# A change to a kernel

A Trainium2 kernel in Tile. Each change is traced through the code before it is run; then its result is given, and at the end why.

## The inputs

From the reference program:

~~~python
D_MODEL = 1024
BATCH = 1
SEQ = 1024
DEPTH = 1
SSM_D_INNER = D_MODEL
SSM_HEAD_DIM = 64
SSM_HEADS = SSM_D_INNER // SSM_HEAD_DIM
SSM_GROUPS = 4
SSM_D_STATE = 128
SSM_CONV = 4
SSM_CHUNK = 128
SSM_CONV_DIM = SSM_D_INNER + 2 * SSM_GROUPS * SSM_D_STATE
SB_HEAD_DIM = 128
SB_HEADS = 4
SB_QBLK = 128
NSA_HEAD_DIM = 64
NSA_Q_HEADS = 8
NSA_KV_HEADS = 2
CMP_STRIDE = 16
CMP_LEN = 2 * CMP_STRIDE
SEL_BLOCK = 64
N_SEL = 8
WINDOW = 512
NSA_QBLK = 32
D_FF = 11 * D_MODEL // 4
FFN_CONV = 3
NORM_EPS = 1e-6
NEG = -1e30
BIG = 1e30
IN_SPLIT_SIZES = (SSM_D_INNER, SSM_CONV_DIM, SSM_HEADS, 3 * SB_HEADS * SB_HEAD_DIM,
                  NSA_Q_HEADS * NSA_HEAD_DIM, 6 * NSA_KV_HEADS * NSA_HEAD_DIM, 3 * NSA_Q_HEADS, 3 * D_MODEL)
D_IN = sum(IN_SPLIT_SIZES)
kernel_name = "hybrid_ssd_stickbreak_nsa_block"
~~~

The reference program's inputs, by name, type and shape:

~~~text
x: float32 [1, 1024, 1024]
pre_mix_norm: float32 [1, 1024]
w_in: float32 [1, 1024, 9000]
ssm_conv_w: float32 [1, 4, 2048]
ssm_conv_b: float32 [1, 2048]
ssm_dt_bias: float32 [1, 16]
ssm_a_log: float32 [1, 16]
ssm_d: float32 [1, 16]
ssm_norm: float32 [1, 1024]
cmp_pos_k: float32 [1, 32, 64]
cmp_w1_k: float32 [1, 2048, 64]
cmp_w2_k: float32 [1, 64, 64]
cmp_pos_v: float32 [1, 32, 64]
cmp_w1_v: float32 [1, 2048, 64]
cmp_w2_v: float32 [1, 64, 64]
w_br_ssm: float32 [1, 1024, 1024]
w_br_sb: float32 [1, 512, 1024]
w_br_nsa: float32 [1, 512, 1024]
w_out: float32 [1, 1024, 1024]
post_mix_norm: float32 [1, 1024]
pre_ffn_norm: float32 [1, 1024]
ffn_w_up: float32 [1, 1024, 5632]
ffn_conv_w: float32 [1, 3, 5632]
ffn_conv_b: float32 [1, 5632]
ffn_w_down: float32 [1, 2816, 1024]
post_ffn_norm: float32 [1, 1024]
~~~

## The kernel

This version passes the check below. Parts that the changes do not touch are left out, as marked.

~~~python
import itertools
from contextlib import ExitStack, nullcontext
import numpy as np
import concourse.bass as bass
import concourse.tile as tile
from concourse import mybir
from concourse._compat import with_exitstack
F32 = mybir.dt.float32
R32 = mybir.dt.float32r
BF = mybir.dt.bfloat16
AF = mybir.ActivationFunctionType
OP = mybir.AluOpType
# ... lines 13 to 15 left out
T = 1024
# ... lines 17 to 75 left out
    def units(w, cols, width=128):
        w = w[:, cols]
        k = w.shape[0] // 128
        u = w.shape[1] // width
        return np.ascontiguousarray(
            w.reshape(k, 128, u, width).transpose(2, 1, 0, 3).reshape(u, 128, k * width))
    def per_channel(v):
        v = v.reshape(-1, v.shape[-1] // 128, 128) if v.ndim > 1 else v.reshape(1, -1, 128)
        return v.transpose(2, 1, 0).reshape(128, -1)
    g = {k: np.asarray(v) for k, v in a.items()}
    x = g.pop("x")[0]
    g = {k: v[0] for k, v in g.items()}
    w = g["w_in"]
    ar = np.arange
    XB, SB, NQ, NK, NG, MG, DT = 1024, 3088, 4624, 5136, 5904, 5928, 3072
    cols = [NK + ar(128), NK + 128 + ar(128)]
    for h in range(4):
        cols += [SB + 512 * s + 128 * h + ar(128) for s in range(3)]
    for q in range(4):
        cols += [XB + 256 * q + ar(256), XB + 1024 + 128 * q + ar(128), XB + 1536 + 128 * q + ar(128),
                 256 * q + ar(256)]
    cols += [MG + ar(3072)]
    wfm = units(w, np.concatenate(cols))
    tm = np.concatenate([NQ + ar(512), NK + 256 + ar(128), NK + 512 + ar(128), NK + 384 + ar(128),
                         NK + 640 + ar(128), DT + ar(16), NG + ar(24)])
    out = {}
    for i, (c0, c1) in enumerate(TM_CHUNKS):
        u = w[:, tm[c0:c1]].reshape(4, 2, 128, c1 - c0).transpose(0, 2, 1, 3)
        out[f"wtm{i}"] = np.ascontiguousarray(u.reshape(4, 128, 2 * (c1 - c0)))
    xorder = np.concatenate([np.r_[2 * q:2 * q + 2, 8 + q, 12 + q] for q in range(4)])
    ch = (xorder[:, None] * 128 + ar(128)).reshape(-1)
    forder = np.stack([ar(NFF), NFF + ar(NFF)], 1).reshape(-1)
    fch = (forder[:, None] * 128 + ar(128)).reshape(-1)
    pv = np.concatenate([
        per_channel(g["pre_mix_norm"]), per_channel(g["pre_ffn_norm"]), per_channel(g["ssm_norm"]),
        per_channel(np.repeat(g["ssm_d"], 64)), per_channel(g["ssm_conv_w"][:, ch]),
        per_channel(g["ssm_conv_b"][ch]), per_channel(g["ffn_conv_w"][:, fch]),
        per_channel(g["ffn_conv_b"][fch]), per_channel(g["post_mix_norm"]),
        per_channel(g["post_ffn_norm"])], axis=1)
    assert pv.shape == (128, PV_N)
    up = g["ffn_w_up"]
    dn = g["ffn_w_down"]
    dns = [units(dn[c * 128:(c + n) * 128], ar(DM)) for c, n in DOWN]
    dns7 = [np.ascontiguousarray(dn[c * 128:(c + 4) * 128].reshape(2, 2, 128, 2, 2, 2, 128)
                                 .transpose(3, 5, 2, 1, 4, 0, 6).reshape(2, 2, 128, 1024)) for c in DOWN7]
    out.update(
        xT=np.ascontiguousarray(x.T), wfm=wfm, pv=np.ascontiguousarray(pv),
        hv=np.ascontiguousarray(np.stack([g["ssm_dt_bias"], g["ssm_a_log"]])),
        pos=np.ascontiguousarray(np.tile(np.stack([g["cmp_pos_k"], g["cmp_pos_v"]]).transpose(2, 0, 1), (2, 1, 1))
                                 .reshape(128, 64)),
        w1=np.ascontiguousarray(np.stack([g["cmp_w1_k"], g["cmp_w1_v"]]).reshape(2, 16, 2, 64, 64)
                                .transpose(0, 2, 3, 1, 4).reshape(2, 128, 1024)),
        w2=np.ascontiguousarray(np.stack([g["cmp_w2_k"], g["cmp_w2_v"]])),
        wb_ssm=units(g["w_br_ssm"], ar(DM)), wb_sb=units(g["w_br_sb"], ar(DM)),
        wb_nsa=units(g["w_br_nsa"], ar(DM)), wo=units(g["w_out"], ar(DM)),
        wup=units(up, fch), **{f"wdn{i}": d for i, d in enumerate(dns)},
        **{f"wds{i}": d for i, d in enumerate(dns7)})
    return out
TM_CHUNKS = [(0, 256), (256, 512), (512, 768), (768, 1064)]
DOWN7 = [6, 10, 14, 18]
DOWN = [(0, 2), (2, 4)]
LAST = [(0, 512), (512, 768), (768, 1024)]
START_GATES = 1
N_GATES = 12
SB_GATES = (12, 14, 16, 18, 22, 24)
SB_LATE = 24
SB_BACK = 3
NSA_FILL = (2, 0)
NSA_SLOTS = 10
NSA_START = 13
NSA_LAG = 3
NSA_EARLY = 0
NSA_AHEAD = 3, 2
NSA_SWITCH = (10, 2)
MM_LAG = 3
SB_FILL = (2.2, 2.2, 2.2, 2)
SSD_AT = (0, 1, 8, 9)
SSD_AHEAD = 6
SSD_FROM = 1
SSD_FILL = 2, 2
# ... lines 156 to 162 stand in the diff
U1_BUFS = 2
SNAPS = 6
OSQ = 6
ORDER7 = (1, 2, 6, 7, 5, 4, 3)
N_FIRST = 4
SB_SLO = 1
SB_WLO = 0
O_POOL = (0, 2)
H_POOL = (0, 1, 3, 5)
T_POOL = (range(8), (0, 1, 2))
T_AT = 3
@with_exitstack
def trunk(ctx: ExitStack, tc: tile.TileContext, A: dict, outT: bass.AP, dbg=None):
    nc = tc.nc
    act = nc.scalar.activation
    V, P = nc.vector, nc.gpsimd
    in_order = [False]
    def pe(f):
        def g(*a, **k):
            i = f(*a, **k)
            return tc.keep_in_program_order(i) if in_order[0] else i
        return g
    mm, tr = pe(nc.tensor.matmul), pe(nc.tensor.transpose)
    def fl(ap):
        return ap.bitcast(F32)
    cp = ctx.enter_context(tc.tile_pool(name="const", reuse_waits="tile", bufs=1))
    dram = ctx.enter_context(tc.tile_pool(name="scratch", reuse_waits="tile", bufs=1, space=DRAM))
    wp = ctx.enter_context(tc.tile_pool(name="w", reuse_waits="tile", bufs=1))
    TABLE = "natural_log_exp_and_others"
    nc.scalar.preload_act_table_set(TABLE)
    mixers = ExitStack()
    tp = mixers.enter_context(tc.tile_pool(name="tables", side="right", reuse_waits="tile", bufs=1))
    tab = tp.tile([128, C_N], F32, name="tab")
    pv = cp.tile([128, PV_N], F32, name="pv")
    ones = cp.tile([128, 128], F32, name="ones")
    V.memset(ones, 1.0)
    eps = cp.tile([128, 1], F32, name="eps")
    V.memset(eps, EPS)
    ident = cp.tile([128, 128], F32, name="ident")
    tri_i = tab[:, C_TI:C_TI + 128]
    rtab = tp.tile([128, 256], R32, name="rtab")
    tri_s_r, neg_tri_r = [rtab[:, 128 * i:128 * (i + 1)] for i in range(2)]
    sb_mask = tab[:, C_SM:C_SM + 256]
    def rsqrt_mean(r, v, ps, n):
        act(r, ps, AF.Ln, scale=1.0 / n, bias=eps)
        V.tensor_scalar(v, ps, 1.0 / n, EPS, op0=OP.mult, op1=OP.add)
        act(r, r, AF.Exp, scale=-0.5)
        V.tensor_tensor(v, v, r, op=OP.mult)
        V.scalar_tensor_tensor(v, v, -0.5, r, op0=OP.mult, op1=OP.mult)
        return V.scalar_tensor_tensor(r, v, 1.5, r, op0=OP.add, op1=OP.mult)
    def sigmoid(dst, src):
        act(dst, src, AF.Exp, scale=-1.0)
        act(dst, dst, AF.Ln, bias=1.0)
        act(dst, dst, AF.Exp, scale=-1.0)
    def pvc(base, i, n=1):
        return pv[:, base + i:base + i + n]
    scr = {}
    def scratch(name, shape):
        scr[name] = dram.tile(shape, F32, name=name, tag=name)
        return scr[name]
    y_d = scratch("y_d", [16 * 128, T])
    yl_d = scratch("yl_d", [4 * 128, T])
    g_d = scratch("g_d", [24 * 128, T])
    x1_d = scratch("x1_d", [DM, T])
    if dbg is not None:
        dbg.update(scr)
    def load_w(src, n, tiles=None, raw=None):
        if raw is None:
            raw = wp.tile([128, n], F32, name="wraw", bufs=2)
        nc.sync.dma_start(raw, src)
        hi, lo = tiles or (wp.tile([128, n], R32, name="whi", bufs=2), wp.tile([128, n], R32, name="wlo", bufs=2))
        act(hi, raw, AF.Copy)
        w = n if tiles else 256
        for c in range(0, n, w):
            s = slice(c, c + w)
            (V if tiles else P).tensor_tensor(lo[:, s], raw[:, s], fl(hi[:, s]), op=OP.subtract)
        return hi, lo
    def fm_unit(pool, w, rhs, nk, halves=(0, 1)):
        hi, lo = w
        out = []
        for h in halves:
            ps = pool.tile([128, 512], F32, name="dense", tag="dense")
            for k in range(nk):
                s = slice(k * 128, (k + 1) * 128)
                for a, b in ((hi, 0), (hi, 1), (lo, 0)):
                    mm(ps, a[:, s], rhs(k, h)[b], start=k == 0 and a is hi and b == 0, stop=k == nk - 1 and a is lo)
            out.append(ps)
        return out
    def half_unit(pool, w, rhs, nk, h, out):
        ps = pool.tile([128, 512], F32, name="dense", tag="dense")
        out.append(ps)
        hi, lo = w
        for k in range(nk):
            s = slice(k * 128, (k + 1) * 128)
            for a, b in ((hi, 0), (hi, 1), (lo, 0)):
                mm(ps, a[:, s], rhs(k, h)[b], start=k == 0 and a is hi and b == 0, stop=k == nk - 1 and a is lo)
            yield
    def hs(h):
        return slice(h * 512, (h + 1) * 512)
    def conv(o, h, ps, taps, bias, halo):
        n = len(taps) - 1
        act(o, ps, AF.Identity, bias=bias, scale=taps[0])
        if h == 0:
            V.tensor_copy(halo[:, :n], ps[:, 512 - n:])
        for d in range(1, n + 1):
            V.scalar_tensor_tensor(o[:, d:], ps[:, :512 - d], taps[d], o[:, d:], op0=OP.mult, op1=OP.add)
            if h == 1:
                V.scalar_tensor_tensor(o[:, :d], halo[:, n - d:n], taps[d], o[:, :d], op0=OP.mult, op1=OP.add)
    st1 = ctx.enter_context(ExitStack())
    hx = ExitStack()
    hp = hx.enter_context(tc.tile_pool(name="hT", reuse_waits="tile", bufs=1))
    h_hi = hp.tile([128, 8, T], R32, name="h_hi")
    h_lo = hp.tile([128, 8, T], R32, name="h_lo")
    psd = st1.enter_context(tc.tile_pool(name="psd", reuse_waits="tile", bufs=2, space=PSUM))
    psa = st1.enter_context(tc.tile_pool(name="psa", reuse_waits="tile", bufs=1, space=PSUM))
    def h_rhs(k, h):
        s = slice(h * 512, (h + 1) * 512)
        return h_hi[:, k, s], h_lo[:, k, s]
    PS_BUFS = dict(s=2, t=2, o=1, b=1)
    def ps_(tag, dt=F32):
        return psa.tile([128, 512], dt, name="ps_" + tag, tag=tag, bufs=PS_BUFS[tag])
    def ps_s():
        return ps_("s")
    def ps_t():
        return ps_("t")
    def ps_o():
        return ps_("o")
    def ps_b(dt=F32):
        return ps_("b", dt)
    def ps_tb():
# ... lines 293 to 315 stand in the diff
        s = slice((k % 2) * n, (k % 2 + 1) * n)
        ts = slice(t * 128, (t + 1) * 128)
# ... lines 318 to 324 stand in the diff
    nc.scalar.dma_start(pv, A["pv"])
    nc.scalar.dma_start(ident, A["c_tab"][:, 0:128])
    for h in range(2):
        for k in range(8):
            x = x_t(F32)
            nc.sync.dma_start(x, A["xT"][k * 128:(k + 1) * 128, hs(h)])
            xs[h].append(x)
            if h == 0 and k in (1, 3, 5):
                tm0.append(tm_part(0, k // 2 + 1, V, tmw))
    nc.sync.dma_start(tab, A["c_tab"][:, 128:])
    V.tensor_copy(rtab, tab[:, C_TS:C_TS + 256])
    factor = []
    def first_half(h, tiles):
        ss = n1p.tile([128, 512], F32, name="ss", bufs=2)
        for k in range(8):
            x, hi = xs[h][k], h_hi[:, k, hs(h)]
            act(hi, x, AF.Copy, scale=pre[:, k:k + 1])
            V.scalar_tensor_tensor(h_lo[:, k, hs(h)], x, pre[:, k:k + 1], fl(hi), op0=OP.mult, op1=OP.subtract)
            if k == 0:
                act(ss, x, AF.Square)
            else:
                sq = n1p.tile([128, 512], F32, name="sq", bufs=2)
# ... lines 347 to 352 stand in the diff
                for m, ps in enumerate(pss):
                    tm_products(ps, 0, tm0, 4 * h + n + m, k)
            yield pss
        yield ss
    def ps_d():
        return psd.tile([128, 512], F32, name="dense", tag="dense")
    def norm(h, ss):
        ps = ps_d()
        for n in range(4):
            mm(ps[:, n:n + 1], ss[:, n * 128:(n + 1) * 128], ones[:, 0:1], start=True, stop=True)
        rt, rq = [n1p.tile([128, 4], F32, name=f"r{n}", bufs=2) for n in "tq"]
        factor.append(rsqrt_mean(rt, ps[:, 4:8], ps[:, 0:4], DM))
        V.tensor_scalar(rq, rt, 0.125, None, op0=OP.mult)
        rb = n1p.tile([128, 4, 128], F32, name="rb")
        act(rb, rt[:, :, None].to_broadcast([128, 4, 128]), AF.Copy)
        r = ps_b()
        for n in range(4):
# ... lines 370 to 376 stand in the diff
        for k in range(8):
# ... lines 378 to 384 stand in the diff
        for n, ps in enumerate(itertools.chain(*pss)):
# ... lines 386 to 399 stand in the diff
        for h in range(2):
            ps, = fm_unit(psd, w, h_rhs, 8, halves=(h,))
            evict(h, ps)
            yield
    def fine_steps(u, evict):
        w = load_w(A["wfm"][u], 1024)
        for h in range(2):
            out = []
            yield from half_unit(psd, w, h_rhs, 8, h, out)
            evict(h, out[0])
    class Fill:
        def __init__(self, *gens):
            self.g = itertools.chain(*gens)
        def take(self, n):
            for _ in itertools.islice(self.g, n):
                pass
        def rest(self):
            for _ in self.g:
                pass
    turn = [0]
    def weights7(wx, src0, src1, n):
        raws = []
        for m, src in enumerate((src0, src1)):
            raw = (wx if turn[0] % 3 == 2 else wp).tile([128, 1024], F32, name="wraw", bufs=1 + (turn[0] % 3 < 2))[:, :2 * n]
            turn[0] += 1
            nc.sync.dma_start(raw, src)
            raws.append(raw)
        a11, a12, a21, a22 = [r[:, s] for r in raws for s in (slice(0, n), slice(n, 2 * n))]
        whi, wlo = [wp.tile([128, 1024], R32, name=f"w{x}", bufs=2)[:, :2 * n] for x in ("hi", "lo")]
        ahi, alo = [wx.tile([128, 512], R32, name=f"a{x}", bufs=1)[:, :n] for x in ("hi", "lo")]
        act(whi, raws[0], AF.Copy)
        P.tensor_tensor(wlo, raws[0], fl(whi), op=OP.subtract)
        f31, f24 = [wx.tile([128, 1024], F32, name=f"uf{x}", bufs=1)[:, :2 * n] for x in range(2)]
        (h31, l31), (h24, l24) = [[wx.tile([128, 1024], R32, name=f"u{x}")[:, :2 * n] for x in ("hi", "lo")]
                                  for _ in range(2)]
        u3, u1, u2, u4 = [x[:, s] for x in (f31, f24) for s in (slice(0, n), slice(n, 2 * n))]
        P.tensor_tensor(u1, a21, a22, op=OP.add)
        P.tensor_tensor(u2, u1, a11, op=OP.add)
        P.tensor_tensor(u4, u2, a12, op=OP.add)
        act(h24, f24, AF.Copy)
        P.tensor_tensor(l24, f24, fl(h24), op=OP.subtract)
        P.tensor_tensor(u3, a11, a21, op=OP.add)
        act(h31, f31, AF.Copy)
        P.tensor_tensor(l31, f31, fl(h31), op=OP.subtract)
        act(ahi, a22, AF.Copy)
        P.tensor_tensor(alo, a22, fl(ahi), op=OP.subtract)
        lo, up = slice(0, n), slice(n, 2 * n)
        return {1: (whi[:, lo], wlo[:, lo]), 2: (whi[:, up], wlo[:, up]), 3: (h24[:, up], l24[:, up]),
                4: (ahi, alo), 5: (h31[:, up], l31[:, up]), 6: (h24[:, lo], l24[:, lo]), 7: (h31[:, lo], l31[:, lo])}
    def product(ps, w, rhs, q, first):
        hi, lo = w[q]
        for k, b in enumerate(rhs[q]):
            s = slice(k * 128, (k + 1) * 128)
            for n, (x, y) in enumerate(((hi, b[0]), (hi, b[1]), (lo, b[0]))):
                mm(ps, x[:, s], y, start=first and k == 0 and n == 0, stop=k == len(rhs[q]) - 1 and n == 2,
                   skip_group_check=True)
    def combos(b11, b12, b21, b22, eng):
        eng.tensor_tensor(b22, b12, b22, op=OP.subtract)
        eng.tensor_tensor(b12, b11, b12, op=OP.subtract)
        eng.tensor_tensor(b11, b22, b11, op=OP.subtract)
        eng.tensor_tensor(b21, b11, b21, op=OP.add)
    gp = hx.enter_context(tc.tile_pool(name="gp", reuse_waits="tile", bufs=2))
    def gates(j0, j1, steps=unit_steps):
        for j in range(j0, j1):
            def evict(h, ps):
                e = gp.tile([128, 512], F32, name="gate_e")
                sigmoid(e, ps)
                nc.sync.dma_start(g_d[j * 128:(j + 1) * 128, hs(h)], e)
# ... lines 468 to 475 stand in the diff
            combos(*b, V)
            for q, n, h in ((1, 0, 0), (2, 4, 0), (3, 4, 1)):
                rhs[q][k] = h_rhs(k + n, h)
            for q, t in zip((6, 5, 4, 7), b):
                rhs[q][k] = t
        for q in (6, 7, 5, 4):
            for k in range(4):
                t, hi, lo = rhs[q][k], x_t(), x_t()
                act(hi, t, AF.Copy)
                V.tensor_tensor(lo, t, fl(hi), op=OP.subtract)
                rhs[q][k] = hi, lo
        Fill(gates(0, START_GATES)).rest()
        def snap(ps):
            t = x_t(F32)
            act(t, ps, AF.Copy)
            return t
        for q, m in itertools.product(range(4), (0, 2, 1)):
            u0 = 6 * q + 2 * m
            halos = [ev.tile([128, 4], F32, name="halo", bufs=4) for _ in range(2)]
            def evict(n, h, ps):
                o = ev.tile([128, 512], F32, name="o")
                if m < 2:
                    cu = q * 4 + 2 * m + n
                    conv(o, h, ps, [pvc(PV_CW, 4 * cu + 3 - d) for d in range(4)], pvc(PV_CB, cu), halos[n])
                act(o, o if m < 2 else ps, AF.Silu)
                nc.sync.dma_start(s_d[(u0 + n) * 128:(u0 + n + 1) * 128, hs(h)], o)
            w = weights7(wx, A["wfm"][U_SSM + u0], A["wfm"][U_SSM + u0 + 1], 512)
            x, y, z, v = ps_d(), ps_s(), ps_t(), (ps_o, ps_b)[m % 2]()
            product(x, w, rhs, 1, True)
            s1 = snap(x)
            product(y, w, rhs, 2, True)
            V.tensor_tensor(y, y, s1, op=OP.add)
            evict(0, 0, y)
            product(x, w, rhs, 6, False)
            s2 = snap(x)
            product(z, w, rhs, 7, True)
            product(x, w, rhs, 5, False)
            s3 = snap(x)
            product(v, w, rhs, 4, True)
            V.tensor_tensor(s2, z, s2, op=OP.subtract)
            V.tensor_tensor(v, v, s2, op=OP.add)
            evict(1, 0, v)
            V.tensor_tensor(z, z, s3, op=OP.subtract)
            evict(1, 1, z)
            product(x, w, rhs, 3, False)
            evict(0, 1, x)
    ssm_units()
    tc.keep_in_program_order(nc.scalar.preload_act_table_set(TABLE))
    early.close()
    both = ExitStack()
    keep = both.enter_context(tc.tile_pool(name="keep", side="right", reuse_waits="tile", bufs=1))
    dte = keep.tile([128, 2, 8, 16], F32, name="dte")
    dta = keep.tile([128, 8, 16], F32, name="dta")
    acu = keep.tile([128, 8, 16], F32, name="acu")
    eac = keep.tile([128, 8, 16], F32, name="eac")
    eend = keep.tile([128, 8, 16], F32, name="eend")
    ac_d = dram.tile([3, 8, 16, 128], BF, name="ac_d", tag="ac_d")
    sel = keep.tile([24, 8], BF, name="sel")
    V.tensor_tensor(sel, ident[0:24, 0:8], ident[0:24, 8:16], op=OP.add)
    V.tensor_tensor(sel, sel, ident[0:24, 16:24], op=OP.add)
    ident_b = keep.tile([128, 128], BF, name="ident_b")
    V.tensor_copy(ident_b, ident)
    mask_d = keep.tile([128, 128], BF, name="mask_d")
    V.tensor_copy(mask_d, tab[:, C_MD:C_MD + 128])
    nsa = ExitStack()
    nsa_stage(nc, tc, nsa, locals())
    nsa.close()
    hd = both.enter_context(tc.tile_pool(name="sb_ssd", side="right", reuse_waits="tile", bufs=2))
    def row_t(dt=F32):
        return hd.tile([128, 512], dt, name="row", bufs=26)
    def ssm_rows(q, ns, row=row_t, halves=(0, 1)):
        for h, n in itertools.product(halves, ns):
            r = ssm[q].setdefault(n, [])
            assert len(r) == h
            r.append(row())
            nc.sync.dma_start(r[h], s_d[(6 * q + n) * 128:(6 * q + n + 1) * 128, hs(h)])
    ssm = [{} for _ in range(4)]
    sb = ExitStack()
    sb_stage(nc, tc, sb, locals())
    sb.close()
    hx.close()
    st2 = ExitStack()
    lop = st2.enter_context(tc.tile_pool(name="lo", reuse_waits="tile", bufs=1))
    third = both.enter_context(tc.tile_pool(name="third", side="right", reuse_waits="tile", bufs=2))
    def third_t(dt=F32):
        return third.tile([128, 512], dt, name="third", bufs=16)
    def lo_t(dt=R32):
        return lop.tile([128, 512], dt, name="lo", bufs=16)
# ... lines 564 to 572 left out
def nsa_stage(nc, tc, es, env):
    E = L(env)
    A, act, V, P, mm, tr, fl = E.A, E.act, E.V, E.P, E.mm, E.tr, E.fl
    ident, ps_s, ps_t, ps_o, ps_b, ps_tb = E.ident, E.ps_s, E.ps_t, E.ps_o, E.ps_b, E.ps_tb
    kp = es.enter_context(tc.tile_pool(name="nsa_k", reuse_waits="tile", bufs=1))
    V_hi = kp.tile([128, 8, 2, 2, 65], R32, name="V_hi")
    V_lo = kp.tile([128, 8, 2, 2, 65], R32, name="V_lo")
# ... lines 580 to 595 left out
    tmw = start.enter_context(tc.tile_pool(name="tm_w2", side="right", reuse_waits="tile", bufs=1))
    early = ExitStack()
    wk = early.enter_context(tc.tile_pool(name="nsa_w", side="right", reuse_waits="tile", bufs=1))
    ks_ = ExitStack()
    kt = ks_.enter_context(tc.tile_pool(name="nsa_kt", side="right", reuse_waits="tile", bufs=1))
# ... lines 601 to 611 left out
    ck = ck_.enter_context(tc.tile_pool(name="cmp", reuse_waits="tile", bufs=1))
# ... lines 613 to 615 left out
    for s in range(2):
# ... lines 617 to 622 left out
        def evict(h, ps):
            for b, g, q in itertools.product(range(2), range(2), range(2)):
# ... lines 625 to 627 left out
        for _ in E.unit_steps(E.U_CMP + s, evict):
# ... lines 629 to 636 left out
        pt = ps_b()
# ... lines 638 to 642 left out
        pk = ps_b()
# ... lines 644 to 655 left out
    kg = es.enter_context(tc.tile_pool(name="nsa_kg", reuse_waits="tile", bufs=1))
    K1 = [kg.tile([128, T], R32, name=f"K1_{a}") for a in range(2)]
    K2 = [kg.tile([128, T], R32, name=f"K2_{a}") for a in range(2)]
    kx_ = ExitStack()
    kx = kx_.enter_context(tc.tile_pool(name="nsa_kx", reuse_waits="tile", bufs=1))
# ... lines 661 to 665 left out
    def keys(g):
        for a in range(2):
            k1, k2 = (K1[a], K2[a]) if g == 0 else (kx.tile([64, T], R32, name="k1"), kx.tile([128, T], R32, name="k2"))
            for c in range(2):
                p = ps_s()
# ... lines 671 to 685 left out
    E.token_major(2, E.load_tm(2, tmw), ev_keys)
# ... lines 687 to 690 left out
    E.token_major(3, E.load_tm(3, tmw), ev_values)
# ... lines 692 to 707 left out
    early.close()
    start.close()
    wk = es.enter_context(tc.tile_pool(name="nsa_q", reuse_waits="tile", bufs=2))
# ... lines 711 to 713 left out
    def compressed(g, i):
# ... lines 715 to 719 left out
        pq = ps_b()
# ... lines 721 to 725 left out
        ps = pq[:, 256:]
# ... lines 727 to 732 left out
        V.tensor_tensor(ps, ps, bias, op=OP.add)
# ... lines 734 to 762 left out
        pt = ps_b()
# ... lines 764 to 776 left out
        Q1 = wk.tile([128, 512], R32, name="Q1", bufs=4)
        Q2 = wk.tile([128, 512], R32, name="Q2", bufs=4)
        p1 = ps_b()
# ... lines 780 to 786 left out
        p2 = ps_b(BF)
# ... lines 788 to 791 left out
    def maxima(g, i):
# ... lines 793 to 796 left out
        for h in range(4):
            for a in range(2):
                lo, hi = k0s[a] * 128, (i + 1) * 128
                parts = [(lo, hi)] if hi - lo <= 512 else [(lo, lo + (hi - lo) // 256 * 128),
                                                          (lo + (hi - lo) // 256 * 128, hi)]
                for n, (c0, c1) in enumerate(parts):
                    pm = ps_t()
# ... lines 804 to 814 left out
        pz = ps_t()
        p3 = pz[:, :256].bitcast(BF)
        m = pz[:, 256:264].rearrange("p (h a) -> p h a", a=2)
        V.tensor_reduce(m, mx, axis=AX, op=OP.max)
# ... lines 819 to 827 left out
    def attend():
        run = []
        def score(g, i, a, kb):
            Q1, Q2, _ = res[g, i]
            pz = ps_s()
# ... lines 833 to 843 left out
            hi = wk.tile([128, 512], R32, name="wT_hi", bufs=W_BUFS[1])
            lo = wk.tile([128, 512], R32, name="wT_lo", bufs=W_BUFS[2])
# ... lines 846 to 849 left out
        def value(w, g, i, a, kb):
# ... lines 851 to 857 left out
            if kb == i:
                oT = wk.tile([128, 512], F32, name="oT", bufs=2)
                act(oT[:65], po[0][:65], AF.Copy)
                later.append((1, lambda: merge(oT, g, i, a)))
        def merge(oT, g, i, a):
            y = res[g, i][2]
            pb = ps_s()
# ... lines 865 to 867 left out
            f = wk.tile([128, 4], F32, name="of")
# ... lines 869 to 872 left out
            if a == 1:
                later.append((2, lambda: finish(g, i, y)))
        def finish(g, i, y):
            pt = ps_s()
# ... lines 877 to 884 left out
        while True:
# ... lines 886 to 888 left out
            wait.append(b and (score(*b), *b))
# ... lines 890 to 900 left out
    next(att)
    slot = [0]
    class Stream:
        def __init__(self, make, ok):
            self.make, self.ok, self.g, self.done, self.at = make, ok, None, 0, 0
        def step(self, n, m=0):
# ... lines 907 to 910 left out
            if next(self.g, 0) == 0:
# ... lines 912 to 919 left out
    for n in range(-2, 17):
# ... lines 921 to 925 left out
        slots = NSA_START if n < 0 else NSA_LAG + 6 if n == 16 else max(NSA_SLOTS - (n in (8, 9)), nb + (nb in (10, 11)))
        it = iter(blocks)
        blocks = [next(it) if (m + 1) * nb // slots > m * nb // slots else None for m in range(slots)]
# ... lines 929 to 931 left out
        for m, b in enumerate(blocks):
# ... lines 933 to 941 left out
            next(att)
# ... lines 943 to 950 left out
    ps = ps_b()
# ... lines 952 to 971 left out
def sb_stage(nc, tc, es, env):
    E = L(env)
    A, act, V, P, mm, tr, fl = E.A, E.act, E.V, E.P, E.mm, E.tr, E.fl
    ident, ps_s, ps_t, ps_o, ps_b = E.ident, E.ps_s, E.ps_t, E.ps_o, E.ps_b
    row_t = E.row_t
    wks = [es.enter_context(tc.tile_pool(name=f"sb_w{c}", reuse_waits="tile", bufs=2)) for c in range(2)]
    def project(h, res):
        res.extend([row_t(R32) for _ in range(2)] for _ in range(6))
# ... lines 980 to 996 left out
            pt = E.psd.tile([128, 512], F32, name="dense", tag="dense")
# ... lines 998 to 1002 left out
        for n, ev in enumerate((ev_q, ev_k, ev_v)):
            yield from E.fine_steps(E.U_SB + 3 * h + n, ev)
    def chain(h, c, ps_z, ps_out, q_hi, q_lo, k_hi, k_lo, v_hi, v_lo):
# ... lines 1006 to 1034 left out
        def carry(kb):
# ... lines 1036 to 1041 left out
            s_hi = tl("s_hi", R32)
            s_lo = tl("s_lo", R32)
# ... lines 1044 to 1047 left out
        def value(kb):
# ... lines 1049 to 1053 left out
            w_hi = tl("w_hi", R32)
            w_lo = tl("w_lo", R32)
# ... lines 1056 to 1060 left out
            last.append(i)
# ... lines 1062 to 1066 left out
        y_hi, y_lo = tl("w_hi", R32), tl("w_lo", R32)
        act(y_hi, po, AF.Copy)
        V.tensor_tensor(y_lo, po, fl(y_hi), op=OP.subtract)
# ... lines 1070 to 1072 left out
    def attend(h, fill, late, *qkv):
        gens = [chain(h, 1, ps_s, ps_o, *qkv), chain(h, 0, ps_t, ps_b, *qkv)]
        n = m = i = 0
        while gens:
            for x in list(gens):
                if len(gens) == 2 and x is gens[1] and n % 2:
                    continue
                if next(x, 0) == 0:
# ... lines 1081 to 1103 left out
def ssd_stage(nc, tc, es, env):
    E = L(env)
    A, act, V, P, mm, tr, fl = E.A, E.act, E.V, E.P, E.mm, E.tr, E.fl
    ident, ps_s, ps_t, ps_o, ps_b, pvc = E.ident, E.ps_s, E.ps_t, E.ps_o, E.ps_b, E.pvc
    y1p = es.enter_context(tc.tile_pool(name="ssd_y1", reuse_waits="tile", bufs=1))
    wk = es.enter_context(tc.tile_pool(name="ssd_w", reuse_waits="tile", bufs=2))
    yb = [es.enter_context(tc.tile_pool(name="ssd_y0", reuse_waits="tile", bufs=1)), y1p]
# ... lines 1111 to 1116 left out
    def scan(q, x0, x1, B, C):
        xs = x0, x1
        first_ce = ce_t()
        states = []
        hs = slice(4 * q, 4 * q + 4)
        ac = acs[q]
        def front(c):
# ... lines 1124 to 1131 left out
            act_marks.append(act(df, df, AF.Exp, scale=-1.0))
# ... lines 1133 to 1137 left out
            pt = ps_t()
            for n in range(2):
                tr(pt[:, n * 128:(n + 1) * 128], xs[n][h][:, cs], ident)
            tr(pt[:, 256:384], B[h][:, cs], ident)
            mm(pt[:, 384:512], B[h][:, cs], C[h][:, cs], start=True, stop=True)
            if c == 0:
                states.append(wk.tile([128, 4, 64], F32, name="state"))
# ... lines 1145 to 1148 left out
            V.tensor_tensor(xd, pt[:, None, :256].rearrange("p a (h d) -> p a h d", h=4).to_broadcast([128, 2, 4, 64]),
                            E.dte[:, :, c, hs, None].to_broadcast([128, 2, 4, 64]), op=OP.mult)
            dve_marks.append(V.tensor_tensor(dec, dec, Bc[:, 1:2, :].to_broadcast([128, 4, 128]), op=OP.mult))
            return c, h, cs, xd, dec, ce, Bc
        def back(c, h, cs, xd, W, ce, Bc):
            state = states[0]
            sf = state.rearrange("p h d -> p (h d)")
            bank = (ps_o if q % 2 else ps_b)()
# ... lines 1157 to 1162 left out
            if c < 7:
# ... lines 1164 to 1168 left out
                else:
                    P.tensor_tensor(state, state, E.eend[:, c, hs, None].to_broadcast([128, 4, 64]), op=OP.mult)
                    V.tensor_tensor(sf, sf, pst, op=OP.add)
            for n in range(2):
                x = xs[n][h][:, cs]
                V.scalar_tensor_tensor(x, x, pvc(PV_D, 2 * q + n), bank[:, n * 128:(n + 1) * 128],
                                       op0=OP.mult, op1=OP.add)
        def norm(h):
            zs = [held[q][n][h] for n in (4, 5)]
            for n, z in enumerate(zs):
                (V if h and q > 1 else P).tensor_tensor(xs[n][h], xs[n][h], z, op=OP.mult)
                act(z, xs[n][h], AF.Square)
            V.tensor_tensor(zs[0], zs[0], zs[1], op=OP.add)
            later.append([SSD_LATE[0], sums, h, zs])
        def sums(h, zs):
            ps = ps_t()
# ... lines 1185 to 1190 left out
            later.append([SSD_LATE[1], out, h, zs, ps])
        def out(h, zs, ps):
# ... lines 1193 to 1195 left out
            for n, z in enumerate(zs):
                V.scalar_tensor_tensor(z, xs[n][h], pvc(PV_SSM, 2 * q + n), ps, op0=OP.mult, op1=OP.mult)
                hi, lo = [(E.third_t if q % 2 else E.row_t)(R32) for _ in range(2)]
# ... lines 1199 to 1225 left out
    def fetch(k0, h):
        out = []
        for k in range(4):
            hi, lo = [yb[h].tile([128, 512], R32, name="y", bufs=8) for n in range(2)]
            loaded.append(nc.sync.dma_start(fl(lo), E.y_d[(k0 + k) * 128:(k0 + k + 1) * 128, E.hs(h)]))
            out.append((hi, lo))
        return out
    def split(ys):
        for hi, lo in ys:
# ... lines 1235 to 1237 left out
    def sb_rows(h):
        out = []
        for k in range(4):
            hi, lo = [yb[h].tile([128, 512], R32, name="y", bufs=8) for n in range(2)]
            for t, d, k0 in ((hi, E.y_d, 8), (lo, E.yl_d, 0)):
                loaded.append(nc.sync.dma_start(fl(t), d[(k0 + k) * 128:(k0 + k + 1) * 128, E.hs(h)]))
            out.append((hi, lo))
        return out
    class Bank:
        def tile(self, *a, **k):
            return ps_s()
    def two_units(br, j0):
        raw = E.wp.tile([128, 1024], F32, name="wraw", bufs=2)
        hi, lo = [E.wp.tile([128, 1024], R32, name=f"w{n}", bufs=2) for n in ("hi", "lo")]
        for m in range(2):
            nc.sync.dma_start(raw[:, E.hs(m)], A["wb_nsa" if br == 2 else "wb_sb"][j0 + m])
        act(hi, raw, AF.Copy)
        for c in range(0, 1024, 256):
            s = slice(c, c + 256)
            P.tensor_tensor(lo[:, s], raw[:, s], fl(hi[:, s]), op=OP.subtract)
        return hi, lo
    def branches(ys):
        pairs = [(br, j0) for br in (2, 1) for j0 in range(0, 8, 2)]
        parts = [(0, 0), (1, 0), (0, 1), (1, 1)] + [(n, h) for n in range(2, 8) for h in range(2)]
        order = [(pairs[n][0], pairs[n][1] + m, h) for n, h in parts for m in range(2)]
        order += [(0, j, 0) for j in range(4)]
        es = []
        def gate_rows():
            if order:
                br, j, h = order.pop(0)
                e = E.row_t()
                es.append((e, nc.sync.dma_start(e, E.g_d[(br * 8 + j) * 128:(br * 8 + j + 1) * 128, E.hs(h)])))
# ... lines 1270 to 1272 left out
        ws = {0: two_units(*pairs[0])}
        for n, h in parts:
            br, j0 = pairs[n]
            if n + 1 not in ws:
                ws[n + 1] = two_units(*pairs[n + 1]) if n < 7 else E.load_w(A["wb_ssm"][0], 1024)
            for m in range(2):
# ... lines 1279 to 1282 left out
                yield from E.half_unit(Bank(), [x[:, E.hs(m)] for x in ws[n]], lambda k, _: ys[br, h][k], 4, h, out)
# ... lines 1284 to 1291 left out
        def evict(j):
# ... lines 1293 to 1298 left out
        for j, k in enumerate((6, 4)):
            w = ws[8] if j == 0 else E.load_w(A["wb_ssm"][j], 1024)
            gens.append(E.half_unit(Bank(), w, lambda k, h: E.ys[k, h], 8, 0, outs[j]))
            yield from itertools.islice(gens[j], k)
        for j, g in enumerate(gens):
            yield from g
            evict(j)
        for j in range(2, 4):
# ... lines 1307 to 1309 left out
            evict(j)
    held = E.ssm
# ... lines 1312 to 1323 left out
    while n == 0 or any(gens):
# ... lines 1325 to 1328 left out
        for q, at in enumerate(SSD_AT):
# ... lines 1330 to 1333 left out
            if gens[q]:
                for m in range(1 + (n > at)):
                    with ExitStack() as behind:
# ... lines 1337 to 1339 left out
                        ended = next(gens[q], 0) == 0
# ... lines 1341 to 1353 left out
def tail_stage(nc, tc, es, env):
    E = L(env)
    A, act, V, P, mm, tr, fl, pvc = E.A, E.act, E.V, E.P, E.mm, E.tr, E.fl, E.pvc
    load_w, fm_unit = E.load_w, E.fm_unit
    mp = es.enter_context(tc.tile_pool(name="hi", reuse_waits="tile", bufs=1))
    def hi_t(dt=R32):
        return mp.tile([128, 512], dt, name="hi", bufs=16)
    lo_t = E.lo_t
    mix, h2 = {}, {}
    hs = E.hs
    br = ExitStack()
    bt = br.enter_context(tc.tile_pool(name="br", reuse_waits="tile", bufs=4))
    E.st1.close()
    psd = es.enter_context(tc.tile_pool(name="psd2", reuse_waits="tile", bufs=6, space=PSUM))
    psn = es.enter_context(tc.tile_pool(name="psn", reuse_waits="tile", bufs=2, space=PSUM))
    order = [(j, 0) for j in range(4)] + [(j, 1) for j in (2, 3, 0, 1)]
    order += [(j0 + m, h) for j0 in (4, 6) for h in range(2) for m in range(2)]
    for j, h in order:
        if h == 0 and j in E.begun:
            e = E.part[h, j]
        else:
            e = bt.tile([128, 512], F32, name="ge")
            nc.sync.dma_start(e, E.g_d[j * 128:(j + 1) * 128, hs(h)])
# ... lines 1377 to 1381 left out
        hi, lo = mix[h, j] = hi_t(), lo_t()
        act(hi, e, AF.Copy)
        V.tensor_tensor(lo, e, fl(hi), op=OP.subtract)
# ... lines 1385 to 1387 left out
    up_ = es.enter_context(tc.tile_pool(name="up", side="right", reuse_waits="tile", bufs=U_BUFS))
    op2 = es.enter_context(tc.tile_pool(name="o", reuse_waits="tile", bufs=1))
    def x_t(dt=R32):
        return op2.tile([128, 512], dt, name="x", bufs=26)
    op = ExitStack()
    ow = op.enter_context(tc.tile_pool(name="ow", reuse_waits="tile", bufs=2))
    rows, w_o = [], {}
    for h in range(2):
        o = [x_t(F32) for _ in range(8)]
        rows.append(o)
# ... lines 1398 to 1429 left out
        if h == 1:
            sums.append(psn.tile([128, 512], F32, name="psn", tag="psn"))
        for j in range(8):
            x = ow.tile([128, 512], F32, name="ox", bufs=8)
            nc.sync.dma_start(x, A["xT"][j * 128:(j + 1) * 128, hs(h)])
# ... lines 1435 to 1439 left out
            else:
                sq = ow.tile([128, 512], F32, name="osq", bufs=OSQ)
                act(sq, o[j], AF.Square)
                sqs.append(sq)
                sum_up(sqs, j)
            nc.sync.dma_start(E.x1_d[j * 128:(j + 1) * 128, hs(h)], o[j])
# ... lines 1446 to 1460 left out
    wx = wx_.enter_context(tc.tile_pool(name="wx", reuse_waits="tile", bufs=2))
    fw = es.enter_context(tc.tile_pool(name="ffn", side="right", reuse_waits="tile", bufs=1))
    def bank():
        return psd.tile([128, 512], F32, name="dense", tag="dense")
# ... lines 1465 to 1486 left out
    def gated(f, h, st):
        m = st[0, h]
        gate_marks.append(V.tensor_tensor(m, st["gelu", h], st[1, h], op=OP.mult))
        if not in_pairs(f):
            nc.sync.dma_start(m_d[f * 128:(f + 1) * 128, hs(h)], m)
# ... lines 1492 to 1500 left out
        if f % 2 and h:
            later.extend(combine(p, even[0], even[1], st[0, 0], m))
# ... lines 1503 to 1527 left out
    def early7(src0, src1):
        a11, a12, a21, a22 = [up_.tile([128, 512], F32, name="snap", bufs=SNAPS) for _ in range(4)]
        for t, src, h in ((a21, src1, 0), (a22, src1, 1), (a11, src0, 0), (a12, src0, 1)):
            nc.sync.dma_start(t, src[:, hs(h)])
        ahi, alo = [wx.tile([128, 512], R32, name=f"a{x}", bufs=1) for x in ("hi", "lo")]
        f31, f24 = [wx.tile([128, 1024], F32, name=f"uf{x}", bufs=1) for x in range(2)]
        (h31, l31), (h24, l24) = [[wx.tile([128, 1024], R32, name=f"u{x}") for x in ("hi", "lo")] for _ in range(2)]
        u3, u1, u2, u4 = [x[:, hs(h)] for x in (f31, f24) for h in range(2)]
        P.tensor_tensor(u1, a21, a22, op=OP.add)
        P.tensor_tensor(u2, u1, a11, op=OP.add)
        P.tensor_tensor(u4, u2, a12, op=OP.add)
        act(h24, f24, AF.Copy)
        P.tensor_tensor(l24, f24, fl(h24), op=OP.subtract)
        P.tensor_tensor(u3, a11, a21, op=OP.add)
        act(h31, f31, AF.Copy)
        P.tensor_tensor(l31, f31, fl(h31), op=OP.subtract)
        act(ahi, a22, AF.Copy)
        P.tensor_tensor(alo, a22, fl(ahi), op=OP.subtract)
        def rest():
            whi, wlo = [E.wp.tile([128, 1024], R32, name=f"w{x}", bufs=2) for x in ("hi", "lo")]
            for h, a in enumerate((a11, a12)):
                act(whi[:, hs(h)], a, AF.Copy)
                P.tensor_tensor(wlo[:, hs(h)], a, fl(whi[:, hs(h)]), op=OP.subtract)
            return {1: (whi[:, hs(0)], wlo[:, hs(0)]), 2: (whi[:, hs(1)], wlo[:, hs(1)]),
                    3: (h24[:, hs(1)], l24[:, hs(1)]), 4: (ahi, alo), 5: (h31[:, hs(1)], l31[:, hs(1)]),
                    6: (h24[:, hs(0)], l24[:, hs(0)]), 7: (h31[:, hs(0)], l31[:, hs(0)])}
        return rest
    def up_pair(f, rhs, between=None, w=None):
        st = {}
        w = w or E.weights7(wx, A["wup"][2 * f], A["wup"][2 * f + 1], 512)
# ... lines 1558 to 1562 left out
        V.tensor_tensor(y, y, s1, op=OP.add)
# ... lines 1564 to 1570 left out
        V.tensor_tensor(s2, z, s2, op=OP.subtract)
# ... lines 1572 to 1574 left out
        V.tensor_tensor(v, v, s2, op=OP.add)
        conv(2 * f + 1, 0, v, st)
        V.tensor_tensor(z, z, s3, op=OP.subtract)
# ... lines 1578 to 1592 left out
    parts = []
    for k in range(4):
# ... lines 1595 to 1605 left out
        parts += [(5, k, t1, hi_t), (4, k, t4, lo_t)]
    for q, k, t, place in sorted(parts, key=lambda x: (-x[0], x[1])):
# ... lines 1608 to 1612 left out
        hi, lo = hi_t(), lo_t()
        return split_to(hi, lo, src)
    def split_to(hi, lo, src, by_psum=False):
# ... lines 1616 to 1621 left out
        V.tensor_tensor(lo, whole, fl(hi), op=OP.subtract)
        return hi, lo
    def m_split(f, h):
        return split_in(m_d[f * 128:(f + 1) * 128, hs(h)])
# ... lines 1626 to 1635 left out
    def weights(c, d):
        return E.weights7(wx, A[f"wds{c}"][d, 0], A[f"wds{c}"][d, 1], 512)
# ... lines 1638 to 1661 left out
    def down_first(f0, nf, ms):
        n = nf * 128
        for j in range(8):
            raw = E.wp.tile([128, 1024], F32, name="wraw", bufs=2)[:, :n]
            nc.sync.dma_start(raw, A["wdn0"][j])
            hi, lo = [up_.tile([128, n], R32, name=f"f{x}", bufs=2) for x in ("hi", "lo")]
            act(hi, raw, AF.Copy)
            P.tensor_tensor(lo, raw, fl(hi), op=OP.subtract)
            pss = fm_unit(psd, (hi, lo), lambda k, h: ms[f0 + k, h], nf)
            for h, ps in enumerate(pss):
                a = x_t(F32)
                acc[h].append(a)
# ... lines 1674 to 1694 left out
    ws = []
    def w_split(j, place):
        ws.append(load_w(A[f"wdn{last}"][j], 512, place, up_.tile([128, 512], F32, name="snap", bufs=SNAPS)))
# ... lines 1698 to 1706 left out
    x1p = es.enter_context(tc.tile_pool(name="x1", reuse_waits="tile", bufs=1))
    x1s = [x1p.tile([128, 8, 512], F32, name=f"x1_{h}") for h in range(2)]
    with tc.issue_after(late.ins):
        for h in range(2):
            nc.sync.dma_start(x1s[h], E.x1_d[:, hs(h)].rearrange("(a p) t -> p a t", p=128))
# ... lines 1712 to 1714 left out
        ps, r = [psn.tile([128, 512], F32, name="psn", tag="psn") for _ in range(2)]
# ... lines 1716 to 1725 left out
        ps = ps[:, :W]
        v = up_.tile([128, 512], F32, name="u1", bufs=U1_BUFS)[:, :W]
        act(v, ps, AF.Identity, scale=1.0 / DM, bias=E.eps)
        act(ps, ps, AF.Ln, scale=1.0 / DM, bias=E.eps)
        act(ps, ps, AF.Exp, scale=-0.5)
        V.tensor_tensor(v, v, ps, op=OP.mult)
        V.scalar_tensor_tensor(v, v, -0.5, ps, op0=OP.mult, op1=OP.mult)
        V.scalar_tensor_tensor(ps, v, 1.5, ps, op0=OP.add, op1=OP.mult)
# ... lines 1734 to 1743 left out
    for s0, s1 in LAST:
# ... lines 1745 to 1755 left out
        for j in range(8):
            ps = bank()
            hi, lo = ws[j]
# ... lines 1759 to 1766 left out
            if wide or j > 0:
                sq = up_.tile([128, 512], F32, name="snap", bufs=SNAPS)
                act(sq[:, :W], a, AF.Square)
                if wide:
                    sqs.append(sq)
# ... lines 1772 to 1782 left out
def kernel(**inputs):
# ... lines 1784 to 1788 left out
    A = {k: nc.dram_tensor("in_" + k, v.shape, mybir.dt.from_np(v.dtype), kind="ExternalInput").ap()
# ... lines 1790 to 1795 left out
~~~

## The check

Each version is built for the chip and then run in the instruction-level simulator with its race detector on. The run must end, and the outputs must be finite and agree with the reference within bounds. A version can fail by a data race, a semaphore race, a deadlock, NaN or inf, wrong values, a read of memory that it has not written, or a refusal by the build. The simulator fills memory that was never written with NaN and refuses most reads of bytes that still belong to an earlier tile. Tile gives a tile its slot at its first write; tiles of one tag take their slots in the order in which the code first writes them, while other ready work may be reordered; a deadlock over slots is found when the kernel is built.

## Change 1, to the kernel above

~~~diff
--- before.py
+++ after.py
@@ -156,7 +156,10 @@
 SSD_LATE = 1, 0
 SSD_ROWS = {3: [(2, range(4), (0,))], 5: [(3, range(4), (0,))], 7: [(2, range(4), (1,)), (3, range(4), (1,))],
             11: [(2, (4, 5), (0,)), (3, (4, 5), (0,))], 14: [(2, (4, 5), (1,)), (3, (4, 5), (1,))]}
-X_BUFS = 36
+X_FIRST = 16
+X_LAST = 20
+TM_FIRST = 6
+H_LO_POOL = (), (3, 7)
 W_BUFS = (3, 4, 4)
 U_BUFS = 4
 U0_BUFS = 6
@@ -293,23 +296,28 @@
         return ps_("t", BF)
     early = ExitStack()
     xp = early.enter_context(tc.tile_pool(name="xt", side="right", reuse_waits="tile", bufs=1))
+    wx0 = early.enter_context(tc.tile_pool(name="wx0", side="right", reuse_waits="tile", bufs=2))
+    ev = early.enter_context(tc.tile_pool(name="ev", side="right", reuse_waits="tile", bufs=2))
+    x_pools, x_turn = [(xp, X_FIRST)], itertools.count()
     def x_t(dt=R32):
-        return xp.tile([128, 512], dt, name="x", bufs=X_BUFS)
+        pool, n = x_pools[X_FIRST <= next(x_turn) < X_FIRST + X_LAST]
+        return pool.tile([128, 512], dt, name="x", bufs=n)
     start = ExitStack()
     tmw = start.enter_context(tc.tile_pool(name="tm_w", side="right", reuse_waits="tile", bufs=1))
     n1 = ExitStack()
     n1p = n1.enter_context(tc.tile_pool(name="n1", side="right", reuse_waits="tile", bufs=1))
     def tm_part(ci, p, eng, tmw, queue=nc.sync):
         n = 2 * (TM_CHUNKS[ci][1] - TM_CHUNKS[ci][0])
-        raw = tmw.tile([128, 592], F32, name="traw", bufs=2)[:, :n]
+        w, bufs = (512, TM_FIRST) if ci < 2 else (592, 4)
+        raw = tmw.tile([128, w], F32, name="traw", bufs=2)[:, :n]
         queue.dma_start(raw, A[f"wtm{ci}"][p])
-        hi = tmw.tile([128, 592], R32, name="thi", bufs=4)[:, :n]
-        lo = tmw.tile([128, 592], R32, name="tlo", bufs=4)[:, :n]
+        hi = tmw.tile([128, w], R32, name="thi", bufs=bufs)[:, :n]
+        lo = tmw.tile([128, w], R32, name="tlo", bufs=bufs)[:, :n]
         act(hi, raw, AF.Copy)
         eng.tensor_tensor(lo, raw, fl(hi), op=OP.subtract)
         return hi, lo
-    def load_tm(ci, pool):
-        return [tm_part(ci, p, P, pool) for p in range(4)]
+    def load_tm(ci, pool, parts=range(4)):
+        return [tm_part(ci, p, P, pool) for p in parts]
     def tm_products(ps, ci, ws, t, k):
         n = TM_CHUNKS[ci][1] - TM_CHUNKS[ci][0]
         hi, lo = ws[k // 2]
@@ -318,7 +326,7 @@
         for m, (a, b) in enumerate(((h_hi, hi), (h_hi, lo), (h_lo, hi))):
             mm(ps[:, :n], a[:, k, ts], b[:, s], start=k == 0 and m == 0, stop=k == 7 and m == 2)
     q_d = scratch("q_d", [2, 8, 128, 256])
-    xs, tm0 = [[], []], []
+    xs, tm0, tm1 = [[], []], [], []
     pre = cp.tile([128, 8], F32, name="pre")
     nc.scalar.dma_start(pre, A["pv"][:, PV_PRE:PV_PRE + 8])
     tm0.append(tm_part(0, 0, V, tmw, nc.scalar))
@@ -347,6 +355,8 @@
                 act(sq, x, AF.Square)
                 with tc.issue_after(factor[0].ins) if h == 1 and k >= 3 else nullcontext():
                     V.tensor_tensor(ss, ss, sq, op=OP.add)
+        if h == 1:
+            tm1.extend(load_tm(1, tmw, range(TM_FIRST - 4)))
         for n in range(0, 4, len(tiles[0])):
             pss = [f() for f in tiles[n // len(tiles[0])]]
             for k in range(8):
@@ -370,7 +380,7 @@
             tr(r[:, n * 128:(n + 1) * 128], rb[:, n, :], ident)
         return rq, r
     def q_out(ci, t, ps, scale):
-        q = tmw.tile([128, 256], F32, name="q_out", bufs=2)
+        q = tmw.tile([128, 256], F32, name="q_out", bufs=4)
         act(q, ps[:, :256], AF.Copy, scale=scale)
         nc.scalar.dma_start(q_d[ci, t], q)
     def normalise(h, r):
@@ -378,7 +388,7 @@
             x = xs[h][k]
             V.scalar_tensor_tensor(x, x, pvc(PV_PRE, k), r, op0=OP.mult, op1=OP.mult)
             act(h_hi[:, k, hs(h)], x, AF.Copy)
-            (P if k % 2 else V).tensor_tensor(h_lo[:, k, hs(h)], x, fl(h_hi[:, k, hs(h)]), op=OP.subtract)
+            (P if k in H_LO_POOL[h] else V).tensor_tensor(h_lo[:, k, hs(h)], x, fl(h_hi[:, k, hs(h)]), op=OP.subtract)
     for h, tiles in ((0, [[ps_s, ps_s, ps_t, ps_t]]), (1, [[ps_o, ps_d], [ps_s, ps_s]])):
         *pss, ss = first_half(h, tiles)
         rq, r = norm(h, ss)
@@ -386,14 +396,15 @@
             q_out(0, 4 * h + n, ps, rq[:, n:n + 1])
         normalise(h, r)
     n1.close()
-    def token_major(ci, ws, evict):
+    def token_major(ci, ws, evict, banks=(ps_t, ps_s) * 4):
         for t in range(8):
-            ps = (ps_t, ps_s)[t % 2]()
+            ps = banks[t]()
             for k in range(8):
                 tm_products(ps, ci, ws, t, k)
             evict(t, ps)
-    token_major(1, load_tm(1, tmw), lambda t, ps: q_out(1, t, ps, 0.125))
+    token_major(1, tm1 + load_tm(1, tmw, range(TM_FIRST - 4, 4)), lambda t, ps: q_out(1, t, ps, 0.125), (ps_t, ps_t, ps_b, ps_t, ps_s, ps_t, ps_s, ps_t))
     start.close()
+    x_pools.append((early.enter_context(tc.tile_pool(name="xu", side="right", reuse_waits="tile", bufs=1)), X_LAST))
     U_CMP, U_SB, U_SSM, U_GATE = 0, 2, 14, 38
     def unit_steps(u, evict):
         w = load_w(A["wfm"][u], 1024)
@@ -468,8 +479,7 @@
             yield from steps(U_GATE + j, evict)
     s_d = scratch("s_d", [24 * 128, T])
     def ssm_units():
-        wx = early.enter_context(tc.tile_pool(name="wx0", side="right", reuse_waits="tile", bufs=2))
-        ev = early.enter_context(tc.tile_pool(name="ev", side="right", reuse_waits="tile", bufs=2))
+        wx = wx0
         rhs = {q: [None] * 4 for q in range(1, 8)}
         for k in range(4):
             b = [xs[h][k + n] for n in (0, 4) for h in range(2)]
~~~

### Trace

1. The hunks, in order.
 - Constants: `X_BUFS = 36` becomes `X_FIRST = 16`, `X_LAST = 20`. `TM_FIRST = 6` and `H_LO_POOL = (), (3, 7)` are new.
 - Pools: `wx0` and `ev` open on the right side directly after `xp`. `x_t` picks a pool by a call counter. `tm_part` takes width 512 and 6 buffers for `ci < 2`, else 592 and 4. `load_tm` takes `parts`.
 - `tm1` is an empty list, filled in `first_half` for `h == 1` with two parts.
 - `q_out` goes from 2 to 4 buffers.
 - `normalise` moves most `h_lo` subtractions from Pool to Vector.
 - `token_major` takes `banks`; chunk 1 uses `ps_t, ps_t, ps_b, ps_t, ps_s, ps_t, ps_s, ps_t`. Pool `xu` opens after `start.close()`.
 - `ssm_units` uses `wx0` and the outer `ev`.

2. The counter in `x_t`. The expression `X_FIRST <= next(x_turn) < X_FIRST + X_LAST` evaluates `next` once. Calls 0 to 15 give index 0. Calls 16 to 35 give index 1, which needs `xu` in the list. Is there a 17th call before the append? The load loop makes 2 x 8 = 16 calls. `first_half`, `norm`, `q_out` and `normalise` take their SBUF tiles from `n1p` and `tmw` only. The next calls are in `ssm_units`, after the append, so no index error arises.

3. Slots of tag `x` in `ssm_units`. The split loop makes 32 calls, 16 to 47, in the order q = 6, 7, 5, 4. Calls 16 to 31 (q 6, 7) and 32 to 35 (q 5, k 0 and 1) fill the 20 slots of `xu`, which never give up a tile until the products end.
 Calls 36 onward return to `xp`, where the 16 rows sit. `zip((6, 5, 4, 7), b)` ties q 6 to `xs[0][0:4]`, q 7 to `xs[1][4:8]`, q 5 to `xs[1][0:4]`, q 4 to `xs[0][4:8]`. Before call 36, 4 + 4 + 2 = 10 rows have had their last read. Trip q 5, k 2 takes 2 of 10, leaves 8, then frees its row: 9. Trip k 3 leaves 7, then 8. The q 4 trips go 8 to 6 to 7, 5 to 6, 4 to 5, 3 to 4.

4. Can a `hi` of q 4 need its own row's slot? At call 40 eight other slots are free, and the scheduler takes from a free pool. A strict rotation would put call 40 onto `xs[0][4]`, the row being read; but with 36 buffers call 40 also had rotated onto slot 4, and that build succeeded, so allocation is not a rotation. After the split, 12 live pairs' tiles hold `xp` and 4 slots remain for `snap`; formerly 36 - 32 = 4. Three snaps are live per unit, so this closes.

5. Order of pools on the right side. Above `tables`, the stack is `xp`, `wx0`, `ev`, `tmw`, `n1`; then `n1.close()` and `start.close()` pop the top two, and `xu` goes on. `early.close()` pops `xu`, `ev`, `wx0`, `xp`. The order is last in, first out throughout. `xu` lies over old `tmw` and `n1` bytes; its first writes are tracked against the releases of those tiles.
 May tiles be declared in `wx0` after `tmw` has been opened above it? `wp` gets its `whi` and `wlo` in `load_w` after `hT` has been opened on the same side, so late declaration works.

6. Space, in bytes per partition. `wx0`: `ahi`, `alo` 4096; `uf0`, `uf1` 8192; `uhi`, `ulo` 2 x 2 x 4096 = 16384; `wraw` 4096; total 32768. `ev`: 2 x 2048 plus the small halos.
 Start phase now: `xp` 32768, `wx0` 32768, `ev` 4096, `tmw` (2 + 6 + 6) x 2048 + 4 x 1024 = 32768, `n1` 4096 + 4096 + 2048 = 10240 plus four tiny tiles. The sum is 112640 plus small tiles.
 The former SSM phase held 73728 + 32768 + 4096 and `gp` 4096 = 114688 plus halos, over the same `cp`, `wp`, `hT` and `tables`. `gp` opens after the start phase. So the new start phase stays about 2 KiB below a total that fitted; four `rt`/`rq` tiles cannot fill that. The SSM phase is 32768 + 40960 + 32768 + 4096 + 4096, again 114688. No space refusal follows.

7. Widths of weights. Chunks 0 and 1 span 256 columns, so `n` = 512 fits width 512. Chunk 2 gives 512 and chunk 3 gives 592, both inside 592. Each pool sees one width: `tmw` serves `ci` 0 and 1, `tm_w2` serves 2 and 3.

8. Slots of `thi`/`tlo`. `tm0` has four parts: one before the loop, then k = 1, 3, 5. `first_half(1)` adds parts 0 and 1 of chunk 1, six in all, so neither waits on `tm0`, whose h = 1 products come later in the code. Would a fifth tile have to wait on products behind it? Not with 6 slots. Parts 2 and 3 come after `normalise(1)`; they wait for `tm0` products already issued, whose inputs are the first-half `h_hi`, `h_lo`. `traw` has 2 slots, each freed by its Pool subtraction, which needs only its own DMA and ACTIVATE. `tm1 + load_tm(1, tmw, range(2, 4))` orders the parts 0 to 3, matching `ws[k // 2]`.

9. Does `normalise` overwrite `h_hi` under chunk 0's products? It does rewrite it, but those products were traced earlier and the dependency is kept as before. The engine choice alone changed. For h = 0, all eight subtractions are on Vector; for h = 1, k = 3 and 7 are on Pool. Operands are `x`, `h_hi`, `h_lo`, all SBUF; the Trainium skill (PSUM page) bars GpSimd only from PSUM. The PSUM tile `r` is read by Vector alone, as its single PSUM input. The result is the same fp32 subtraction.

10. PSUM banks of chunk 1. `banks` has eight entries for t 0 to 7. At t = 2 `ps_b()` wants the one `b` bank, held by `r` until the last `x * pre * r` in `normalise(1)`. Does that Vector work wait on anything from t = 2? It needs the transposes into `r` and the rows only, so no cycle forms. t = 3 takes a third `ps_t`, waiting for the eviction of t = 0; t = 5 and 7 likewise. The `s` banks from `first_half(1)` are freed by `q_out(0, ...)`. A fresh tile starts with `start=True`, whose flag clears the bank's bits as the PSUM page states, and no second tile shares the bank. The default `(ps_t, ps_s) * 4` reproduces the former alternation for chunks 2 and 3.

11. `q_out`: four 1 KiB slots; each ACTIVATE writes `q` before its DMA reads it, with the reuse tracked. Names: `ev` and `wx0` are bound in `trunk` before `ssm_units` runs; its nested `evict` reads the same `ev`.

12. Weighing. The riskiest new access is the return of `x_t` to `xp` at call 36, where `hi`/`lo` tiles take slots of rows still being consumed; the ten rows already finished there close it. Second is the single `b` bank at t = 2, closed because `r` depends on nothing later. Space lies below a former peak. The forecast is that the version passes, the remaining doubt being slot ordering inside the scheduler.

Verdict before the run: it passes the check (chance of passing: 90 in 100).

### Result

The version passed the check.

## Why change 1 passed

A near version deadlocked:

~~~text
DeadlockException: Deadlock detected!
Tile x_1202 (needed by I-1203, InstActivation from kernel.py::500) is waiting for a slot of tag 'x' (without tag= or offset=, a tile's tag is its name) of pool 'xu' (bufs=20); all of that tag's slots are held by x_833, x_834, x_837, x_838, x_841, x_842, x_845, x_846, x_849, x_850, x_853, x_854, x_857, x_858, x_861, x_862, x_865, x_866, x_869, x_870.
Tile uhi_1282 (needed by I-1287, InstActivation from kernel.py::450) is waiting for a slot of tag 'uhi' (without tag= or offset=, a tile's tag is its name) of pool 'wx0' (bufs=2); all of that tag's slots are held by uhi_1142, uhi_1144.
[cut]
~~~

From that version to this one:

~~~diff
--- before.py
+++ after.py
@@ -301,5 +301,5 @@
     x_pools, x_turn = [(xp, X_FIRST)], itertools.count()
     def x_t(dt=R32):
-        pool, n = x_pools[next(x_turn) % (X_FIRST + X_LAST) >= X_FIRST]
+        pool, n = x_pools[X_FIRST <= next(x_turn) < X_FIRST + X_LAST]
         return pool.tile([128, 512], dt, name="x", bufs=n)
     start = ExitStack()
~~~

The place most easily broken is `x_t`, now spread over two pools. Calls 0 to 15 are the rows, 16 to 47 the `hi`/`lo` pairs, and 48 onward the snaps, three per unit over 12 units. `X_FIRST <= next(x_turn) < X_FIRST + X_LAST` sends only calls 16 to 35 to `xu`. These are all of q 6 and q 7 and two pairs of q 5, read by `product` until the last unit. Calls from 36 on stay in `xp`, where 12 pair tiles leave 4 slots that the snaps reuse.

The near version took the count `% (X_FIRST + X_LAST)`, so calls 52 to 71 went to `xu` again. Call 52 is the second snap of the second unit. The message shows `x_1202` waiting on `xu` while ten pairs, `x_833`, `x_834` to `x_869`, `x_870`, hold all 20 slots. The ACTIVATE is likely the one in `snap`. Those pairs are released only after products that follow this snap in the code. The wait of `uhi_1282` in `wx0` likely follows from it: the stalled unit's weights `uhi_1142` and `uhi_1144` are not released.

The deciding rule, from code and message: a short-lived tile must not need a slot of a full tag whose holders are released only by later work that itself waits for that tile. A simulator pass settles nothing about a chip run, which is not run.

The trace in hindsight. The forecast was right. Steps 2 to 4 decided it: calls 16 to 35 fill `xu`, everything later returns to `xp`, and 4 slots remain for `snap`. Step 12 ranked call 36 as riskiest; the near version broke at call 52, a snap, which the count in step 4 also covers.

Step 8 is false in "each freed by its Pool subtraction": the `tm0` parts pass `V`, so Vector frees those `traw` slots; only the chunk 1 parts use Pool. No cycle follows.

The result settles the doubt about slot ordering in steps 4 and 12, the late tiles in `wx0` of step 5, and the space total of step 6, for this build. No step's conclusion needed a left-out line.

To carry over. When one tag is split over two pools by a call counter, number every call to the end of the last loop and check that no short-lived tile lands in the pool filled by tiles that live until the end. A counter that wraps needs this check past its first period.
